# A change to a kernel

A Trainium2 kernel in raw Bass. Each change is traced through the code before it is run; then its result is given, and at the end why.

## The inputs

From the reference program:

~~~python
D_MODEL = 1024
BATCH = 1
SEQ = 256
DEPTH = 1
DEC_BATCH = 8
DEC_SEQ = 8
PAST_LEN = 2048
PAGE_SIZE = 128
N_BRANCH = 4
BRANCH_W = D_MODEL // 4
POOL_WINDOWS = (2, 4, 8, 16)
POOL_GROUPS = len(POOL_WINDOWS)
POOL_GW = BRANCH_W // POOL_GROUPS
POOL_HIST = max(POOL_WINDOWS) - 1
CONF_WIDTH = 31
CONF_HIST = CONF_WIDTH - 1
SCONV_WIDTH = 3
SCONV_HIST = SCONV_WIDTH - 1
CHUNK = 128
SGU_HEADS = 4
SGU_HW = BRANCH_W // SGU_HEADS
N_GROUPS = 4
EXPERTS_PER_GROUP = 8
N_EXPERTS = N_GROUPS * EXPERTS_PER_GROUP
TOP_K = 2
D_EXPERT = D_MODEL // 4
RMS_EPS = 1e-6
LN_EPS = 1e-5
COLS = (BRANCH_W, 2 * BRANCH_W, 3 * BRANCH_W, 2 * BRANCH_W, N_BRANCH * D_MODEL)
IN_COLS = sum(COLS)
SPLITS = [sum(COLS[:i + 1]) for i in range(len(COLS) - 1)]
kernel_name = 'hybrid_pool_conv_sgu_hmoe_step'
~~~

The reference program's inputs, by name, type and shape:

~~~text
x_prompt: float32 [1, 256, 1024]
x_sample: float32 [8, 8, 1024]
state_pool: float32 [1, 8, 15, 256]
state_conv: float32 [1, 8, 30, 256]
state_sconv: float32 [1, 8, 2, 256]
norm1_g: float32 [1, 1024]
w_in: float32 [1, 1024, 6144]
pool_w: float32 [1, 4, 64, 64]
pool_scale: float32 [1, 256]
conf_dw: float32 [1, 31, 256]
conf_dw_b: float32 [1, 256]
conf_ln_g: float32 [1, 256]
conf_ln_b: float32 [1, 256]
sconv_w: float32 [1, 3, 256]
sgu_ln_g: float32 [1, 256]
sgu_ln_b: float32 [1, 256]
sgu_ws: float32 [1, 4, 128, 128]
sgu_b: float32 [1, 4, 128]
w_branch: float32 [1, 4, 256, 1024]
w_out: float32 [1, 1024, 1024]
norm2_g: float32 [1, 1024]
router_g: float32 [1, 1024, 4]
router_g_b: float32 [1, 4]
router_e: float32 [1, 1024, 32]
router_e_b: float32 [1, 32]
w_gate: float32 [1, 32, 1024, 256]
w_up: float32 [1, 32, 1024, 256]
w_down: float32 [1, 32, 256, 1024]
final_g: float32 [1024]
~~~

## The kernel

This version passes the check below. Parts that the changes do not touch are left out, as marked.

~~~python
from contextlib import ExitStack
import concourse.bass as bass
from concourse import mybir
F32 = mybir.dt.float32
F32R = mybir.dt.float32r
I32 = mybir.dt.int32
ALU = mybir.AluOpType
ACT = mybir.ActivationFunctionType
AX_X = mybir.AxisListType.X
P = 128
D = 1024
KT = D // P
NPR, NB, NS = 256, 8, 8
NSM = NB * NS
T = NPR + NSM
TILES = ((0, 128), (128, 128), (256, 64))
NT = len(TILES)
# ... lines 18 to 20 left out
HP, HC, HS = 15, 30, 2
CW, SW = 31, 3
WINDOWS = (2, 4, 8, 16)
# ... lines 24 to 38 stand in the diff
LS = HS + NPR
EP, EC, ES = LP + NB * (HP + NS), LC + NB * (HC + NS), LS + NB * (HS + NS)
PRM = dict(dw=0, dwb=31, lng=32, lnb=33, sw=34, vg=37, vb=38, ps=39)
NPRM = 40
def build(nc, a, o):
# ... lines 44 to 47 left out
    def sem(name):
        if name not in sems:
            sems[name] = ctx.enter_context(nc.semaphore(name))
        return sems[name]
    class Steps:
        def __init__(self, eng, name):
            self.eng, self.sem, self.n = eng, sem(name), 0
        def step(self, ins):
            self.n += 1
# ... lines 57 to 65 stand in the diff
    before = sb("before", [P, P])
    ones = sb("ones", [P, P])
    mean_w = sb("mean_w", [P, P])
    g2b = sb("g2b", [P, D])
    gfb = sb("gfb", [P, D])
# ... lines 71 to 74 left out
    ss = sb("ss", [P, NT])
    ms = sb("ms", [P, NT])
    root = sb("root", [P, NT])
    rstd = sb("rstd", [P, NT])
    epsb = sb("epsb", [P, 1])
    banks = [ctx.enter_context(nc.psum_tensor(f"bank{i}", [P, 512], F32)) for i in range(8)]
    mixer = ExitStack()
    def pa(name, shape, dt=F32):
        return sb(name, shape, dt, mixer)
# ... lines 84 to 86 left out
    brh = pa("brh", [P, NBR * CT, T], F32R)
    brl = pa("brl", [P, NBR * CT, T], F32R)
    merged = pa("merged", [P, KT, T])
    raw = [pa(f"raw{q}", [P, KT + CT, CH]) for q in range(2)]
    wh = [pa(f"wh{q}", [P, KT + CT, CH], F32R) for q in range(2)]
    wl = [pa(f"wl{q}", [P, KT + CT, CH], F32R) for q in range(2)]
# ... lines 93 to 99 stand in the diff
    conv_rows = pa("conv_rows", [NB * HC // 2, 2, BW])
    sconv_rows = pa("sconv_rows", [NB * HS, BW])
    ws_rows = pa("ws_rows", [P, 4, P])
    wsT = pa("wsT", [P, 4, P])
    wsS = pa("wsS", [NSM, 4, NSM])
    bS = pa("bS", [P, CT, P])
# ... lines 106 to 125 left out
    moe = ExitStack()
    def pb(name, shape, dt=F32):
# ... lines 128 to 142 stand in the diff
    gsh = pb("gsh", [P, NT, NG])
    geq = pb("geq", [P, NT, NG])
# ... lines 145 to 148 left out
    lem = pb("lem", [P, NT, NE])
    eqm = pb("eqm", [P, NT, NE])
    oh = [pb(f"oh{w}", [P, NT, NE]) for w in range(2)]
    topv = [pb(f"topv{w}", [P, NT]) for w in range(2)]
# ... lines 153 to 175 stand in the diff
    w_br3 = a["w_branch"][0].rearrange("b (k p) n -> p (b k) n", p=P)
    x_rows = [a["x_prompt"][0, 0:128, :], a["x_prompt"][0, 128:256, :],
              a["x_sample"].rearrange("b s d -> (b s) d")]
    y_rows = [o["y_prompt"][0, 0:128, :], o["y_prompt"][0, 128:256, :],
              o["y_sample"].rearrange("b s d -> (b s) d")]
    w_gate4 = a["w_gate"][0].rearrange("e (p k) f -> e p k f", k=KT)
    w_up4 = a["w_up"][0].rearrange("e (p k) f -> e p k f", k=KT)
    w_down4 = a["w_down"][0].rearrange("e (p k) d -> e p k d", k=FK)
    def seg(ext, base, hist):
        return ext[:, :, base:base + NB * (hist + NS)].rearrange("p c (b s) -> p c b s", b=NB)
    def smp(ap):
        return ap[:, :, NPR:T].rearrange("p c (b s) -> p c b s", b=NB)
    N_SMALL = 8 + 3 + 1 + 4
    N_SMALL2 = 6
    raw_in = [sem("raw_in0"), sem("raw_in1")]
# ... lines 191 to 196 stand in the diff
        for t, (_, n) in enumerate(TILES):
            sp.dma_start(x_tok[0:n, t, :], x_rows[t]).then_inc(x_in[t], 16)
        sp.dma_start(g1b[:, :], a["norm1_g"][0:1, :].to_broadcast([P, D])).then_inc(sem("g1_in"), 16)
# ... lines 200 to 222 left out
        sp.wait_ge(sem("const_done"), 3)
# ... lines 224 to 226 left out
        for c in range(2, N_PROJ):
            sp.wait_ge(sem("lo_done"), c - 1)
            load_plain(c)
            if c == 3:
                s2 = sem("small2_in")
                sp.dma_start(g2b[:, :], a["norm2_g"][0:1, :].to_broadcast([P, D])).then_inc(s2, 16)
                sp.dma_start(gfb[:, :], a["final_g"].rearrange("(u d) -> u d", u=1).to_broadcast([P, D])).then_inc(s2, 16)
                sp.dma_start(rg[:, :, :], a["router_g"][0].rearrange("(p k) g -> p k g", k=KT)).then_inc(s2, 16)
                sp.dma_start(re[:, :, :], a["router_e"][0].rearrange("(p k) g -> p k g", k=KT)).then_inc(s2, 16)
                sp.dma_start(rb[:, 0:NG], a["router_g_b"][0:1, :].to_broadcast([P, NG])).then_inc(s2, 16)
                sp.dma_start(rb[:, NG:NG + NE], a["router_e_b"][0:1, :].to_broadcast([P, NE])).then_inc(s2, 16)
                sp.dma_start(o["pool_s"][0, :, 0:HP - NS, :],
# ... lines 239 to 249 stand in the diff
                sp.wait_ge(sem("lo_done"), i * 4 + (N_PROJ + m - 1))
                sp.dma_start(raw[q][:, 0:KT, :],
                             w_in3[:, :, bass.ds(i * D + (N_PROJ + m) * CH, CH)]).then_inc(raw_in[q], 16)
                sp.dma_start(raw[q][:, KT:KT + CT, :],
                             w_br3[:, bass.ds(i * CT, CT), m * CH:(m + 1) * CH]).then_inc(wbr_in[q], 16)
        for c in range(FIRST_OUT, FIRST_OUT + N_OUT):
            sp.wait_ge(sem("lo_done"), c - 1)
            load_plain(c)
            if c == FIRST_OUT + 1:
                sp.wait_ge(sem("v_tok_done"), 2)
                sp.dma_start(o["sguv_p"][0, 0], v_tok[:, 1, :]).then_inc(sem("out_dma"), 16)
                sp.dma_start(o["sguv_s"][0].rearrange("b s c -> (b s) c"),
                             v_tok[0:NSM, 2, :]).then_inc(sem("out_dma"), 16)
                sp.wait_ge(sem("tail_done"), 2)
                sp.dma_start(o["pool_p"][0, 0], tail_sb[32 - HP:32, 0, :]).then_inc(sem("out_dma"), 16)
                sp.dma_start(o["conv_p"][0, 0], tail_sb[32 - HC:32, 1, :]).then_inc(sem("out_dma"), 16)
                sp.dma_start(o["sconv_p"][0, 0], tail_sb[32 - HS:32, 2, :]).then_inc(sem("out_dma"), 16)
                sp.dma_start(tail_dram.rearrange("x r c -> r x c"),
                             tail_sb[32:TAIL, :, :]).then_inc(sem("tail_out"), 16)
# ... lines 269 to 275 stand in the diff
                e = p * 2 + j
                sp.dma_start(wgu[s][j][:, 0, :, :], w_gate4[e]).then_inc(sem(f"wgu_in{s}"), 16)
                sp.dma_start(wgu[s][j][:, 1, :, :], w_up4[e]).then_inc(sem(f"wgu_in{s}"), 16)
# ... lines 279 to 303 stand in the diff
            with sp.Fori(0, NE) as e:
                sp.wait_ge(sem("ov_free"), e + 1)
# ... lines 306 to 319 stand in the diff
        g = nc.gpsimd
        const = sem("const_done")
        g.memset(ss[:, :], 1.0)
        g.memset(epsb[:, :], LN_EPS)
        g.memset(pw[:, :, :], 0.0).then_inc(const, 1)
        g.memset(ident[:, :], 0.0).then_inc(const, 1)
        pool.wait_ge(const, 2)
        g.affine_select(out=ident[:, :], in_=ident[:, :], compare_op=ALU.not_equal, fill=1.0, base=0,
                        pattern=[[-1, P]], channel_multiplier=1).then_inc(const, 1)
        g.memset(before[:, :], 1.0).then_inc(const, 1)
        g.iota(invc[:, :, :], pattern=[[0, CT], [1, NPR]], base=1, channel_multiplier=0,
               allow_small_or_imprecise_dtypes=True)
        pool.wait_ge(const, 4)
        g.affine_select(out=before[:, :], in_=before[:, :], compare_op=ALU.is_gt, fill=0.0, base=0,
# ... lines 334 to 340 stand in the diff
        g.memset(zext[:, :, 0:HS], 0.0).then_inc(const, 1)
        def lo(c, q, kn):
            pool.wait_ge(sem("hi_done"), c + 1)
            g.tensor_tensor(wl[q][:, 0:kn, :], raw[q][:, 0:kn, :], wh[q][:, 0:kn, :].bitcast(F32),
                            ALU.subtract).then_inc(sem("lo_done"), 1)
# ... lines 346 to 348 left out
        g.affine_select(out=ws_rows[:, :, :], in_=ws_rows[:, :, :], compare_op=ALU.is_ge, fill=0.0, base=0,
                        pattern=[[0, 4], [-1, P]], channel_multiplier=1).then_inc(sem("ws_masked"), 1)
# ... lines 351 to 357 left out
        g.tensor_copy(rw[:, :, NG:NG + NE], re[:, :, :]).then_inc(sem("rw_done"), 1)
# ... lines 359 to 365 left out
        pool.wait_ge(sem("out_dma"), 16 * 7)
        pool.wait_ge(sem("tail_out"), 16)
        g.iota(iog[:, :, :], pattern=[[0, NT], [1, NG]], base=-NG, channel_multiplier=0,
# ... lines 369 to 427 stand in the diff
        pe.wait_ge(sem("const_done"), 3)
        for u in range(2 * NT):
            t, h = u // 2, u % 2
            n = TILES[t][1]
# ... lines 432 to 532 left out
        def gate_tile(i, j, extra=None):
            q, cols = (j // 2) % 2, slice((j % 2) * P, (j % 2 + 1) * P)
# ... lines 535 to 575 left out
            pe.wait_ge(sem("n2_done"), t + 1)
# ... lines 577 to 585 left out
        for t, (t0, n) in enumerate(TILES):
# ... lines 587 to 591 left out
        for t in range(NT):
            for u in range(t + 1):
                last = mm(banks[7][:, t * NE:(t + 1) * NE], (before if u == t else ones)[:, :], both[:, u, :],
                          start=(u == 0), stop=(u == t))
# ... lines 596 to 637 stand in the diff
                        q = 64 * j
                        last = mm(psY[half][q:q + 64, :], hhT[s][:, k, q:q + 64],
# ... lines 640 to 657 stand in the diff
            with pe.Fori(0, NE) as e:
                pe.wait_ge(sem("ov_in"), e * 48 + 48)
                for t, (t0, n) in enumerate(TILES):
                    pe.wait_ge(sem("ov_acc"), e * NT + (t + 1))
                    for k in range(KT):
                        last = mm(psG[0][0:n, :].rearrange("p (w f) -> p w f", w=2), xn2T[:, k, t0:t0 + n],
                                  wgu[0][0][:, :, k, :], start=(k == 0), stop=(k == KT - 1))
                    last.then_inc(sem("ov_gu"), 1)
                    pe.wait_ge(sem("ov_h"), e * NT + (t + 1))
# ... lines 667 to 669 left out
                    pe.wait_ge(sem("ov_hte"), e * NT + (t + 1))
                    for half in range(2):
                        for k in range(FK):
                            last = mm(psY[half][0:n, :], hhT[0][:, k, 0:n],
# ... lines 674 to 679 stand in the diff
        act.wait_ge(sem("const_done"), 1)
        for t, (_, n) in enumerate(TILES):
# ... lines 682 to 684 left out
            f(junk[0:n, :], x_tok[0:n, t, :], ACT.Square, accum_out=ss[0:n, t:t + 1]).then_inc(sem("x_sq"), 1)
        act.wait_ge(sem("x_ms"), 1)
        f(root[:, :], ms[:, :], ACT.Sqrt).then_inc(sem("x_root"), 1)
        def hi(c, q, kn):
            act.wait_ge(raw_in[q], (c - q) // 2 * 16 + 16 if isinstance(c, int) else c * 8 + (16 - 8 * q))
# ... lines 690 to 695 left out
        for u in range(2 * NT):
            t, h = u // 2, u % 2
            t0, n = TILES[t]
# ... lines 699 to 708 left out
                act.wait_ge(sem("const_done"), 6)
# ... lines 710 to 780 left out
        for t, (_, n) in enumerate(TILES):
# ... lines 782 to 784 left out
            else:
                act.wait_ge(sem("wo_mm"), NT * N_OUT)
                act.wait_ge(sem("out_dma"), 16 * 7)
                act.wait_ge(sem("tail_out"), 16)
            f(junk2[0:n, :], x_tok[0:n, t, :], ACT.Square, accum_out=ss[0:n, t:t + 1]).then_inc(sem("n2_sq"), 1)
# ... lines 790 to 847 stand in the diff
        own = Steps(dve, "dve_step")
        def mean_square(ready, count, done):
            dve.wait_ge(sem(ready), count)
            v.tensor_scalar(ms[:, :], ss[:, :], 1.0 / D, RMS_EPS, ALU.mult, ALU.add).then_inc(sem(done), 1)
        mean_square("x_sq", NT, "x_ms")
# ... lines 853 to 856 left out
        for t, (_, n) in enumerate(TILES):
            v.scalar_tensor_tensor(xs[0:n, t, :], x_tok[0:n, t, :], rstd[0:n, t:t + 1], g1b[0:n, :],
                                   ALU.mult, ALU.mult).then_inc(sem("xs_done"), 1)
        for u in range(2 * NT):
            t, h = u // 2, u % 2
            t0, n = TILES[t]
# ... lines 863 to 866 left out
        dve.wait_ge(sem("const_done"), 6)
# ... lines 868 to 874 left out
        dve.wait_ge(sem("const_done"), 6)
# ... lines 876 to 1030 left out
        for c in range(N_OUT):
            for t, (_, n) in enumerate(TILES):
                dve.wait_ge(sem("wo_mm"), NT * c + t + 1)
                xc = x_tok[0:n, t, c * CH:(c + 1) * CH]
                v.tensor_tensor(xc, xc, banks[3 * (c % 2) + t][0:n, 0:CH], ALU.add).then_inc(sem("wo_add"), 1)
        mean_square("n2_sq", NT, "n2_ms")
        dve.wait_ge(sem("n2_root"), 1)
# ... lines 1038 to 1040 left out
        dve.wait_ge(sem("out_dma"), 16 * 7)
        dve.wait_ge(sem("tail_out"), 16)
        for t, (_, n) in enumerate(TILES):
            v.scalar_tensor_tensor(xn2[0:n, t, :], x_tok[0:n, t, :], rstd[0:n, t:t + 1], g2b[0:n, :],
                                   ALU.mult, ALU.mult).then_inc(sem("n2_done"), 1)
        for t, (t0, n) in enumerate(TILES):
# ... lines 1047 to 1049 left out
        def op(ins):
            own.step(ins)
            own.last()
        def wide(x, n):
            return x.unsqueeze(2).to_broadcast([P, NT, n])
        dve.wait_ge(sem("lg_mm"), 1)
        dve.wait_ge(sem("moe_const"), 1)
# ... lines 1057 to 1081 left out
        v.tensor_tensor(both[:, :, :], oh[0][:, :, :], oh[1][:, :, :], ALU.add).then_inc(sem("both_done"), 1)
        v.tensor_tensor(tidx[:, :], topv[1][:, :], topv[0][:, :], ALU.subtract).then_inc(sem("tdiff_done"), 1)
        dve.wait_ge(sem("rt_exp"), 2)
        op(v.tensor_reduce(psel[:, :], gex[:, :, :], axis=AX_X, op=ALU.add))
        v.reciprocal(psel[:, :], psel[:, :])
        op(v.tensor_scalar(tw[0][:, :], ex[:, :], 1.0, None, ALU.add))
# ... lines 1088 to 1145 stand in the diff
            v.memset(ovs[:, :], 0.0).then_inc(sem("ov_free"), 1)
            v.memset(ov_cw[:, :], 0.0).then_inc(sem("ov_acc"), 1)
            with dve.Fori(0, NE) as e:
                dve.wait_ge(sem("ov_acc"), e * NT + 1)
                v.tensor_copy(ov_cw[:, :], cwo[:, :, e]).then_inc(sem("ov_cw"), 1)
                dve.wait_ge(sem("ov_cw"), e + 1)
# ... lines 1152 to 1174 stand in the diff
        'conf_dw', 'conf_dw_b', 'conf_ln_g', 'conf_ln_b', 'sconv_w', 'sgu_ln_g', 'sgu_ln_b', 'sgu_ws', 'sgu_b',
        'w_branch', 'w_out', 'norm2_g', 'router_g', 'router_g_b', 'router_e', 'router_e_b', 'w_gate', 'w_up',
# ... lines 1177 to 1197 left out
~~~

## The check

Each version is built for the chip and then run in the instruction-level simulator with its race detector on. The run must end, and the outputs must be finite and agree with the reference within bounds. A version can fail by a data race, a semaphore race, a deadlock, NaN or inf, wrong values, a read of memory that it has not written, or a refusal by the build. The simulator fills memory that was never written with NaN and refuses most reads of bytes that still belong to an earlier tile.

## Change 1, to the kernel above

~~~diff
--- before.py
+++ after.py
@@ -24,15 +24,17 @@
 NG, EG = 4, 8
 NE = NG * EG
 PAIRS = NE // 2
+QE = 4
+QUADS = NE // QE
 F = 256
 FK = F // P
 CAP = 64
+QS = QE * CAP
 CH = 256
 N_PROJ = 2048 // CH
 N_GATE = NBR * D // CH
 N_OUT = D // CH
 TAIL = 96
-BIG = 1.0e6
 RMS_EPS, LN_EPS = 1e-6, 1e-5
 LP = HP + NPR
 LC = HC + NPR
@@ -57,9 +59,6 @@
             ins.then_inc(self.sem, 1)
         def last(self):
             self.eng.wait_ge(self.sem, self.n)
-    xn2_dram = nc.dram_tensor("xn2_rows", (T, D), F32).ap()
-    rec_dram = nc.dram_tensor("slot_records", (NE * CAP, 4), F32).ap()
-    y_dram = nc.dram_tensor("expert_rows", (2 * T, D), F32).ap()
     tail_dram = nc.dram_tensor("state_tail_rows", (3, NSM, BW), F32).ap()
     x_tok = sb("x_tok", [P, NT, D])
     ident = sb("ident", [P, P])
@@ -93,7 +92,6 @@
     sig = [pa(f"sig{q}", [P, T]) for q in range(2)]
     prod = [pa(f"prod{q}", [P, T]) for q in range(2)]
     g1b = pa("g1b", [P, D])
-    zrow = pa("zrow", [P, 512])
     prm_rows = pa("prm_rows", [NPRM, BW])
     prm = pa("prm", [P, CT, NPRM])
     pool_rows = pa("pool_rows", [NB * HP, BW])
@@ -128,15 +126,19 @@
         return sb(name, shape, dt, moe)
     wgu = [[pb(f"wgu{s}{j}", [P, 2, KT, F]) for j in range(2)] for s in range(2)]
     wd = [[pb(f"wd{s}{j}", [P, FK, D]) for j in range(2)] for s in range(2)]
-    xn2 = pb("xn2", [P, NT, D])
     xn2T = pb("xn2T", [P, KT, T])
-    xg = [pb(f"xg{s}", [P, D]) for s in range(2)]
-    xgT = [pb(f"xgT{s}", [P, KT, P]) for s in range(2)]
+    xnh = pb("xnh", [P, NT, D], F32R)
+    xnl = pb("xnl", [P, NT, D], F32R)
+    xgT = pb("xgT", [P, KT, QS])
+    onehot = pb("onehot", [P, NT, QE, CAP], F32R)
+    onehot_s = pb("onehot_s", [P, NT, QE, CAP], F32R)
+    slot_tok = pb("slot_tok", [P, 2, T], F32R)
+    slot_w = pb("slot_w", [P, 2])
+    yl = pb("yl", [P, 2, D], F32R)
     sg = [pb(f"sg{s}", [P, F]) for s in range(2)]
     hh = [pb(f"hh{s}", [P, F]) for s in range(2)]
     hhT = [pb(f"hhT{s}", [P, FK, P]) for s in range(2)]
-    yy = [pb(f"yy{s}", [P, D]) for s in range(2)]
-    junk2 = xgT[0][:, :, :].rearrange("p k t -> p (k t)")
+    junk2 = xgT[:, :, :].rearrange("p k t -> p (k t)")[:, 0:D]
     lgt = pb("lgt", [P, NT, NG + NE])
     iog = pb("iog", [P, NT, NG])
     ioe = pb("ioe", [P, NT, NE])
@@ -153,23 +155,19 @@
     tidx = pb("tidx", [P, NT])
     tw = [pb(f"tw{w}", [P, NT]) for w in range(2)]
     both = pb("both", [P, NT, NE])
-    posx = pb("posx", [P, NT, NE])
+    pos = pb("pos", [P, NT, NE])
     over = pb("over", [P, NT, NE])
-    ebase = pb("ebase", [P, NT, NE])
+    cwt = pb("cwt", [P, NT, NE])
     cwo = pb("cwo", [P, NT, NE])
     rtmp = pb("rtmp", [P, NT, NE])
-    slotf = [pb(f"slotf{w}", [P, NT]) for w in range(2)]
-    sloti = [pb(f"sloti{w}", [P, NT], I32) for w in range(2)]
-    rec = pb("rec", [P, NT, 2, 4])
-    recz = pb("recz", [P, PAIRS, 4])
-    recs = pb("recs", [P, PAIRS, 4])
-    tok_i = pb("tok_i", [P, PAIRS], I32)
-    row_i = pb("row_i", [P, PAIRS], I32)
+    slot_no = pb("slot_no", [P, CAP])
     ovs = pb("ovs", [P, 1])
     flag_i = pb("flag_i", [P, 1], I32)
     ov_cw = pb("ov_cw", [P, NT])
-    ytk = [wgu[t // 2][t % 2][:, :, :, :].rearrange("p w k f -> p (w k f)")[:, 0:2 * D] for t in range(NT)]
     ex = pb("ex", [P, NT])
+    with nc.sbuf_tensor("xn2", [P, NT, D], F32) as xn2:
+        pass
+    yh = pb("yh", [P, 2, D], F32R)
     moe.close()
     w_in3 = a["w_in"][0].rearrange("(k p) n -> p k n", p=P)
     w_out3 = a["w_out"][0].rearrange("(k p) n -> p k n", p=P)
@@ -191,6 +189,14 @@
     wbr_in = [sem("wbr_in0"), sem("wbr_in1")]
     x_in = [sem(f"x_in{t}") for t in range(NT)]
     FIRST_OUT = N_PROJ + N_GATE
+    ring = banks[0:3]
+    psG = banks[3:5]
+    psT = banks[5]
+    psY = banks[6:8]
+    BACK = [(t, half) for t in range(NT) for half in range(2)]
+    IN_BANK = (0, 1, 2, 0)
+    BACK_BANK = (1, 2, 0, 1, 2, 0)
+    TURN_BANK = (1, 2)
     block = ctx.enter_context(nc.Block())
     @block.sync
     def _(sp):
@@ -239,11 +245,6 @@
                              a["state_pool"][0, :, NS:HP, :]).then_inc(sem("out_dma"), 16)
                 sp.dma_start(o["conv_s"][0, :, 0:HC - NS, :],
                              a["state_conv"][0, :, NS:HC, :]).then_inc(sem("out_dma"), 16)
-            if c == 5:
-                sp.wait_ge(sem("const_done"), 6)
-                for r in range(5):
-                    sp.dma_start(y_dram[r * P:(r + 1) * P, :].rearrange("p (h d) -> p h d", h=2),
-                                 zrow[:, :].unsqueeze(1).to_broadcast([P, 2, 512])).then_inc(sem("zero_out"), 16)
         with sp.Fori(0, NBR) as i:
             for m in range(4):
                 q = m % 2
@@ -269,7 +270,6 @@
         sp.wait_ge(sem("wo_mm"), NT * N_OUT)
         sp.wait_ge(sem("out_dma"), 16 * 7)
         sp.wait_ge(sem("tail_out"), 16)
-        sp.wait_ge(sem("zero_out"), 16 * 5)
         sp.wait_ge(sem("wsS_in"), 16 * NB)
         def load_pair(p, s):
             for j in range(2):
@@ -279,25 +279,30 @@
         def load_down(p, s):
             for j in range(2):
                 sp.dma_start(wd[s][j][:, :, :], w_down4[p * 2 + j]).then_inc(sem(f"wd_in{s}"), 16)
-        for p in range(2):
-            load_pair(p, p)
-            load_down(p, p)
-            if p == 0:
-                sp.dma_start(o["pool_s"][0, :, HP - NS:HP, :],
-                             tail_dram[0].rearrange("(b s) c -> b s c", b=NB)).then_inc(sem("out_dma"), 16)
-                sp.dma_start(o["conv_s"][0, :, HC - NS:HC, :],
-                             tail_dram[1].rearrange("(b s) c -> b s c", b=NB)).then_inc(sem("out_dma"), 16)
-                sp.dma_start(o["sconv_s"][0],
-                             tail_dram[2].rearrange("(b s) c -> b s c", b=NB)[:, NS - HS:NS, :]).then_inc(sem("out_dma"), 16)
-        with sp.Fori(1, PAIRS // 2) as i:
-            for s in range(2):
-                sp.wait_ge(sem("gu_mm"), i * 2 + (s - 1))
-                for j in range(2):
-                    sp.dma_start(wgu[s][j][:, 0, :, :], w_gate4[i * 4 + (2 * s + j)]).then_inc(sem(f"wgu_in{s}"), 16)
-                    sp.dma_start(wgu[s][j][:, 1, :, :], w_up4[i * 4 + (2 * s + j)]).then_inc(sem(f"wgu_in{s}"), 16)
-                sp.wait_ge(sem("dn_mm"), i * 2 + (s - 1))
-                for j in range(2):
-                    sp.dma_start(wd[s][j][:, :, :], w_down4[i * 4 + (2 * s + j)]).then_inc(sem(f"wd_in{s}"), 16)
+        load_pair(0, 0)
+        load_pair(1, 1)
+        load_down(0, 0)
+        sp.dma_start(o["pool_s"][0, :, HP - NS:HP, :],
+                     tail_dram[0].rearrange("(b s) c -> b s c", b=NB)).then_inc(sem("out_dma"), 16)
+        sp.dma_start(o["conv_s"][0, :, HC - NS:HC, :],
+                     tail_dram[1].rearrange("(b s) c -> b s c", b=NB)).then_inc(sem("out_dma"), 16)
+        sp.dma_start(o["sconv_s"][0],
+                     tail_dram[2].rearrange("(b s) c -> b s c", b=NB)[:, NS - HS:NS, :]).then_inc(sem("out_dma"), 16)
+        def load_quad(i):
+            sp.wait_ge(sem("gu_mm"), i * 2 + 1)
+            load_pair(i * 2 + 2, 0)
+            if not isinstance(i, int):
+                sp.wait_ge(sem("dn_mm"), i * 2)
+            load_down(i * 2 + 1, 1)
+            sp.wait_ge(sem("gu_mm"), i * 2 + 2)
+            load_pair(i * 2 + 3, 1)
+            sp.wait_ge(sem("dn_mm"), i * 2 + 1)
+            load_down(i * 2 + 2, 0)
+        load_quad(0)
+        with sp.Fori(1, QUADS - 1) as i:
+            load_quad(i)
+        sp.wait_ge(sem("dn_mm"), PAIRS - 2)
+        load_down(PAIRS - 1, 1)
         sp.wait_ge(sem("flag_ready"), 1)
         flag = sp.value_load(flag_i[0:1, 0:1], min_val=0, max_val=2 * T)
         with sp.If(flag > 0):
@@ -306,14 +311,10 @@
                 sp.dma_start(wgu[0][0][:, 0, :, :], w_gate4[e]).then_inc(sem("ov_in"), 16)
                 sp.dma_start(wgu[0][0][:, 1, :, :], w_up4[e]).then_inc(sem("ov_in"), 16)
                 sp.dma_start(wd[0][0][:, :, :], w_down4[e]).then_inc(sem("ov_in"), 16)
-        for s in range(2):
-            sp.wait_ge(sem(f"y_out{s}"), 16 * PAIRS // 2)
-        for t, (t0, n) in enumerate(TILES):
-            sp.dma_start(ytk[t][0:n, :],
-                         y_dram[2 * t0:2 * (t0 + n), :].rearrange("(t w) d -> t (w d)", w=2)).then_inc(sem(f"yt_in{t}"), 16)
+            sp.wait_ge(sem("ov_free"), NE + 1)
         for t, (_, n) in enumerate(TILES):
             sp.wait_ge(sem("y_done"), t + 1)
-            sp.dma_start(y_rows[t], ytk[t][0:n, 0:D]).then_inc(sem("out_dma"), 16)
+            sp.dma_start(y_rows[t], x_tok[0:n, t, :]).then_inc(sem("out_dma"), 16)
         sp.wait_ge(sem("out_dma"), 16 * (7 + 3 + NT))
     @block.gpsimd
     def _(pool):
@@ -334,7 +335,6 @@
                         pattern=[[1, P]], channel_multiplier=-1).then_inc(const, 1)
         g.memset(ones[:, :], 1.0)
         g.memset(mean_w[:, :], 1.0 / BW)
-        g.memset(zrow[:, :], 0.0)
         g.memset(wsS[:, :, :], 0.0)
         g.memset(pext[:, :, 0:HP], 0.0)
         g.memset(cext[:, :, 0:HC], 0.0)
@@ -369,59 +369,13 @@
                allow_small_or_imprecise_dtypes=True)
         g.iota(ioe[:, :, :], pattern=[[0, NT], [1, NE]], base=-NE, channel_multiplier=0,
                allow_small_or_imprecise_dtypes=True)
-        g.iota(ebase[:, :, :], pattern=[[0, NT], [1, PAIRS], [CAP * PAIRS, 2]], base=0, channel_multiplier=0,
+        g.iota(slot_no[:, :], pattern=[[1, CAP]], base=0, channel_multiplier=0,
                allow_small_or_imprecise_dtypes=True)
-        for w in range(2):
-            g.iota(rec[:, :, w, 0], pattern=[[2 * P, NT]], base=w, channel_multiplier=2,
-                   allow_small_or_imprecise_dtypes=True)
-            g.iota(rec[:, :, w, 2], pattern=[[P, NT]], base=0, channel_multiplier=1,
-                   allow_small_or_imprecise_dtypes=True)
-        g.memset(rec[:, :, :, 3], 0.0)
-        g.memset(recz[:, :, 0:1], BIG)
-        g.memset(recz[:, :, 1:2], 0.0)
-        g.memset(recz[:, :, 2:3], BIG)
-        g.memset(recz[:, :, 3:4], 0.0)
-        g.memset(lgt[:, :, :], 0.0)
-        g.memset(xg[0][:, :], 0.0)
-        g.memset(xg[1][:, :], 0.0).then_inc(sem("moe_const"), 1)
-        pool.wait_ge(sem("moe_const"), 1)
-        pool.dma_start(rec_dram.rearrange("(p r) c -> p r c", p=P), recz[:, :, :]).then_inc(sem("rec_init"), 16)
-        pool.wait_ge(sem("rec_init"), 16)
-        pool.wait_ge(sem("rec_ready"), 1)
-        for w in range(2):
-            for t, (_, n) in enumerate(TILES):
-                pool.indirect_dma_start(
-                    out=rec_dram, out_offset=bass.IndirectOffsetOnAxis(ap=sloti[w][0:n, t:t + 1], axis=0),
-                    in_=rec[0:n, t, w, :], in_offset=None, bounds_check=NE * CAP - 1,
-                    oob_is_err=False).then_inc(sem("rec_out"), 16)
-        pool.wait_ge(sem("rec_out"), 16 * 2 * NT)
-        pool.dma_start(recs[:, :, :], rec_dram.rearrange("(p r) c -> p r c", p=P)).then_inc(sem("rec_in"), 16)
-        pool.wait_ge(sem("rec_in"), 16)
-        g.tensor_copy(tok_i[:, :], recs[:, :, 2])
-        g.tensor_copy(row_i[:, :], recs[:, :, 0]).then_inc(sem("idx_ready"), 1)
-        pool.wait_ge(sem("idx_ready"), 1)
-        pool.wait_ge(sem("xn2_out"), 16 * NT)
-        pool.wait_ge(sem("zero_out"), 16 * 5)
-        def gather(p):
-            if p >= 2:
-                pool.wait_ge(sem("xt_mm"), p - 1)
-            pool.indirect_dma_start(
-                out=xg[p % 2][:, :], out_offset=None, in_=xn2_dram,
-                in_offset=bass.IndirectOffsetOnAxis(ap=tok_i[:, p:p + 1], axis=0),
-                bounds_check=T - 1, oob_is_err=False).then_inc(sem(f"xg_in{p % 2}"), 16)
-        def scatter(p):
-            pool.wait_ge(sem("ye_act"), p + 1)
-            pool.wait_ge(sem("ye_dve"), p + 1)
-            pool.indirect_dma_start(
-                out=y_dram, out_offset=bass.IndirectOffsetOnAxis(ap=row_i[:, p:p + 1], axis=0),
-                in_=yy[p % 2][:, :], in_offset=None, bounds_check=2 * T - 1,
-                oob_is_err=False).then_inc(sem(f"y_out{p % 2}"), 16)
-        gather(0)
-        gather(1)
-        for p in range(PAIRS):
-            if p + 2 < PAIRS:
-                gather(p + 2)
-            scatter(p)
+        g.memset(lgt[:, :, :], 0.0).then_inc(sem("moe_const"), 1)
+        for t, (_, n) in enumerate(TILES):
+            pool.wait_ge(sem("xn_hi"), t + 1)
+            g.tensor_tensor(xnl[0:n, t, :], xn2[0:n, t, :], xnh[0:n, t, :].bitcast(F32),
+                            ALU.subtract).then_inc(sem("xn_lo"), 1)
     @block.tensor
     def _(pe):
         mm, tr = nc.tensor.matmul, nc.tensor.transpose
@@ -596,42 +550,57 @@
         last.then_inc(sem("cum_mm"), 1)
         pe.wait_ge(sem("ovs_done"), 1)
         mm(banks[7][:, 256:257], ones[:, :], ovs[:, :], start=True, stop=True).then_inc(sem("ovs_mm"), 1)
-        psX = banks[0], banks[1]
-        psG = banks[2], banks[3]
-        psT = banks[4]
-        psY = banks[5], banks[6]
-        def rows_in(p, s):
-            pe.wait_ge(sem(f"xg_in{s}"), xg_target(p, s))
-            if not (isinstance(p, int) and p == 0):
-                pe.wait_ge(sem("xe_done"), p)
-            for k in range(KT):
-                last = tr(psX[k // 4][:, (k % 4) * P:(k % 4 + 1) * P], xg[s][:, k:D:KT], ident[:, :])
-            last.then_inc(sem("xt_mm"), 1)
-        def xg_target(p, s):
-            return 16 * (p // 2 + 1) if isinstance(p, int) else p * 8 + (16 - 8 * s)
-        def gate_up(p, s):
-            pe.wait_ge(sem("xe_done"), p + 1)
-            pe.wait_ge(sem(f"wgu_in{s}"), xg_target(p, s) * 4)
+        def rows_in(i):
+            pe.wait_ge(sem("g_built"), i + 1)
+            for u in range(4):
+                if not (isinstance(i, int) and i == 0):
+                    if u == 0:
+                        pe.wait_ge(sem("xg_done"), i * 4)
+                    elif u == 3:
+                        pe.wait_ge(sem("xg_done"), i * 4 + 1)
+                elif u == 3:
+                    pe.wait_ge(sem("xg_done"), 1)
+                for j in range(2):
+                    k = 2 * u + j
+                    out = ring[IN_BANK[u]][:, j * QS:(j + 1) * QS]
+                    for t, (_, n) in enumerate(TILES):
+                        slots = onehot[0:n, t, :, :].rearrange("p e c -> p (e c)")
+                        mm(out, xnh[0:n, t, k:D:KT], slots, start=(t == 0), stop=False)
+                        last = mm(out, xnl[0:n, t, k:D:KT], slots, start=False, stop=(t == NT - 1))
+                last.then_inc(sem("ga_mm"), 1)
+        def weights_in(i):
+            pe.wait_ge(sem("cwt_done"), 1)
+            for m in range(2):
+                for t, (_, n) in enumerate(TILES):
+                    slots = onehot[0:n, t, 2 * m:2 * m + 2, :].rearrange("p e c -> p (e c)").bitcast(F32)
+                    last = mm(psT[:, 256 + 2 * m:258 + 2 * m], slots, cwt[0:n, t, bass.ds(i * QE + 2 * m, 2)],
+                              start=(t == 0), stop=(t == NT - 1))
+            last.then_inc(sem("cw_mm"), 1)
+        def gate_up(p, s, i):
+            pe.wait_ge(sem("xg_done"), i * 4 + 4)
+            pe.wait_ge(sem(f"wgu_in{s}"), i * 64 + 64)
             if not (isinstance(p, int) and p < 2):
                 pe.wait_ge(sem("h_done"), p - 1)
             for k in range(KT):
                 for j in range(2):
                     q = 64 * j
-                    last = mm(psG[s][q:q + 64, :].rearrange("p (w f) -> p w f", w=2), xgT[s][:, k, q:q + 64],
+                    last = mm(psG[s][q:q + 64, :].rearrange("p (w f) -> p w f", w=2),
+                              xgT[:, k, (2 * s + j) * CAP:(2 * s + j + 1) * CAP],
                               wgu[s][j][:, :, k, :], start=(k == 0), stop=(k == KT - 1), tile_position=(0, q))
             last.then_inc(sem("gu_mm"), 1)
-        def down(p, s):
+        def turn_hidden(p, s, i):
             pe.wait_ge(sem("h_done"), p + 1)
+            pe.wait_ge(sem("cw_ev"), i + 1)
             if not (isinstance(p, int) and p == 0):
                 pe.wait_ge(sem("hte_done"), p)
             for k in range(FK):
                 last = tr(psT[:, k * P:(k + 1) * P], hh[s][:, k:F:FK], ident[:, :])
             last.then_inc(sem("ht_mm"), 1)
+        def down(p, s, i):
             pe.wait_ge(sem("hte_done"), p + 1)
-            pe.wait_ge(sem(f"wd_in{s}"), xg_target(p, s) * 2)
+            pe.wait_ge(sem(f"wd_in{s}"), i * 32 + 32)
             if not (isinstance(p, int) and p == 0):
-                pe.wait_ge(sem("ye_act"), p)
-                pe.wait_ge(sem("ye_dve"), p)
+                pe.wait_ge(sem("yl_done"), p * 2)
             for half in range(2):
                 for k in range(FK):
                     for j in range(2):
@@ -640,18 +609,60 @@
                                   wd[s][j][:, k, half * 512:(half + 1) * 512],
                                   start=(k == 0), stop=(k == FK - 1), tile_position=(0, q))
             last.then_inc(sem("dn_mm"), 1)
-        rows_in(0, 0)
-        gate_up(0, 0)
-        with pe.Fori(0, PAIRS // 2 - 1) as i:
-            for m in (1, 2):
-                rows_in(i * 2 + m, m % 2)
-                gate_up(i * 2 + m, m % 2)
-                down(i * 2 + (m - 1), (m - 1) % 2)
-        rows_in(PAIRS - 1, 1)
-        gate_up(PAIRS - 1, 1)
-        down(PAIRS - 2, 0)
-        down(PAIRS - 1, 1)
+        def back(i, after):
+            pe.wait_ge(sem("yl_done"), i * 4 + 4)
+            pe.wait_ge(sem("st_ev"), i * 2 + 2)
+            for u, (t, half) in enumerate(BACK):
+                t0, n = TILES[t]
+                if u >= 3:
+                    pe.wait_ge(sem("sc_add"), i * 6 + (u - 2))
+                elif after == "rows":
+                    pe.wait_ge(sem("xg_done"), i * 4 + (10 + u))
+                out = ring[BACK_BANK[u]][0:n, :]
+                for m in range(2):
+                    for y, first in ((yh, True), (yl, False)):
+                        last = mm(out, slot_tok[:, m, t0:t0 + n], y[:, m, half * 512:(half + 1) * 512],
+                                  start=(m == 0 and first), stop=(m == 1 and not first))
+                last.then_inc(sem("sc_mm"), 1)
+        def turn_slots(i):
+            pe.wait_ge(sem("gs_built"), i + 1)
+            for m in range(2):
+                if isinstance(i, int) and i == 0:
+                    pe.wait_ge(sem("xg_done"), 4 + 2 + m)
+                else:
+                    pe.wait_ge(sem("sc_add"), i * 6)
+                for t, (t0, n) in enumerate(TILES):
+                    last = tr(ring[TURN_BANK[m]][:, t0:t0 + n],
+                              onehot_s[0:n, t, 2 * m:2 * m + 2, :].rearrange("p e c -> p (e c)").bitcast(F32),
+                              ident[0:n, 0:n])
+                last.then_inc(sem("st_mm"), 1)
+        def quad(i):
+            first, end = isinstance(i, int) and i == 0, isinstance(i, int) and i == QUADS - 1
+            if not first:
+                turn_hidden(i * 2 - 1, 1, i)
+            gate_up(i * 2, 0, i)
+            if not first:
+                down(i * 2 - 1, 1, i - 1)
+            gate_up(i * 2 + 1, 1, i)
+            turn_hidden(i * 2, 0, i)
+            if not end:
+                rows_in(i + 1)
+                pe.wait_ge(sem("hte_done"), i * 2 + 1)
+                weights_in(i + 1)
+            if not first:
+                back(i - 1, None if end else "rows")
+            down(i * 2, 0, i)
+            turn_slots(i)
+        pe.wait_ge(sem("xn_lo"), NT)
+        rows_in(0)
+        weights_in(0)
         pe.wait_ge(sem("flag_ready"), 1)
+        quad(0)
+        with pe.Fori(1, QUADS - 1) as i:
+            quad(i)
+        quad(QUADS - 1)
+        turn_hidden(PAIRS - 1, 1, QUADS - 1)
+        down(PAIRS - 1, 1, QUADS - 1)
         flag = pe.value_load(flag_i[0:1, 0:1], min_val=0, max_val=2 * T)
         with pe.If(flag > 0):
             pe.wait_ge(sem("ov_free"), 1)
@@ -674,6 +685,7 @@
                                       wd[0][0][:, k, half * 512:(half + 1) * 512],
                                       start=(k == 0), stop=(k == FK - 1))
                     last.then_inc(sem("ov_dn"), 1)
+        back(QUADS - 1, None)
     @block.scalar
     def _(act):
         f = nc.scalar.activation
@@ -790,58 +802,65 @@
         act.wait_ge(sem("n2_ms"), 1)
         f(root[:, :], ms[:, :], ACT.Sqrt).then_inc(sem("n2_root"), 1)
         for t, (t0, n) in enumerate(TILES):
-            act.wait_ge(sem("n2_done"), t + 1)
-            act.dma_start(xn2_dram[t0:t0 + n, :], xn2[0:n, t, :]).then_inc(sem("xn2_out"), 16)
-        for t, (t0, n) in enumerate(TILES):
             act.wait_ge(sem("n2T_mm"), 2 * t + 1)
             f(xn2T[:, 0:4, t0:t0 + n], banks[2 * t][:, :].rearrange("p (k c) -> p k c", c=P)[:, :, 0:n],
               ACT.Copy).then_inc(sem("n2T_act"), 1)
+        for t, (_, n) in enumerate(TILES):
+            f(xnh[0:n, t, :], xn2[0:n, t, :], ACT.Copy).then_inc(sem("xn_hi"), 1)
         act.wait_ge(sem("gsh_done"), 1)
         f(gex[:, :, :], gsh[:, :, :], ACT.Exp).then_inc(sem("rt_exp"), 1)
         act.wait_ge(sem("tdiff_done"), 1)
         f(ex[:, :], tidx[:, :], ACT.Exp).then_inc(sem("rt_exp"), 1)
-        def rows_out(p, s):
-            act.wait_ge(sem("xt_mm"), p + 1)
-            if not (isinstance(p, int) and p < 2):
-                act.wait_ge(sem("gu_mm"), p - 1)
-            f(xgT[s][:, 0:4, :], banks[0][:, :].rearrange("p (k c) -> p k c", c=P), ACT.Copy)
-            f(xgT[s][:, 4:8, :], banks[1][:, :].rearrange("p (k c) -> p k c", c=P), ACT.Copy).then_inc(sem("xe_done"), 1)
+        def rows_out(i):
+            for u in range(4):
+                act.wait_ge(sem("ga_mm"), i * 4 + (u + 1))
+                f(xgT[:, 2 * u:2 * u + 2, :], ring[IN_BANK[u]][:, :].rearrange("p (k c) -> p k c", k=2),
+                  ACT.Copy).then_inc(sem("xg_done"), 1)
         def silu(p, s):
             act.wait_ge(sem("gu_mm"), p + 1)
             if not (isinstance(p, int) and p < 2):
                 act.wait_ge(sem("h_done"), p - 1)
-            f(sg[s][:, :], banks[2 + s][:, 0:F], ACT.Silu).then_inc(sem("sg_done"), 1)
-        def y_out(p, s):
+            f(sg[s][:, :], psG[s][:, 0:F], ACT.Silu).then_inc(sem("sg_done"), 1)
+        def y_high(p, s):
             act.wait_ge(sem("dn_mm"), p + 1)
-            if not (isinstance(p, int) and p < 2):
-                act.wait_ge(sem(f"y_out{s}"), p * 8 - 8 * s)
-            f(yy[s][:, 0:512], banks[5][:, :], ACT.Copy).then_inc(sem("ye_act"), 1)
-        act.wait_ge(sem("n2_root"), 1)
-        rows_out(0, 0)
-        silu(0, 0)
-        with act.Fori(0, PAIRS // 2 - 1) as i:
+            for half in range(2):
+                f(yh[:, s, half * 512:(half + 1) * 512], psY[half][:, :], ACT.Copy).then_inc(sem("yh_done"), 1)
+        def slots_out(i):
             for m in range(2):
-                rows_out(i * 2 + (m + 1), (m + 1) % 2)
-                silu(i * 2 + (m + 1), (m + 1) % 2)
-                y_out(i * 2 + m, m)
-        rows_out(PAIRS - 1, 1)
-        silu(PAIRS - 1, 1)
-        y_out(PAIRS - 2, 0)
-        y_out(PAIRS - 1, 1)
+                act.wait_ge(sem("st_mm"), i * 2 + (m + 1))
+                f(slot_tok[:, m, :], ring[TURN_BANK[m]][:, 0:T], ACT.Copy).then_inc(sem("st_ev"), 1)
+        def quad(i):
+            first, end = isinstance(i, int) and i == 0, isinstance(i, int) and i == QUADS - 1
+            silu(i * 2, 0)
+            if not first:
+                y_high(i * 2 - 1, 1)
+            silu(i * 2 + 1, 1)
+            if not end:
+                rows_out(i + 1)
+            y_high(i * 2, 0)
+            slots_out(i)
+        rows_out(0)
+        act.wait_ge(sem("xn_lo"), NT)
+        quad(0)
+        with act.Fori(1, QUADS - 1) as i:
+            quad(i)
+        quad(QUADS - 1)
+        y_high(PAIRS - 1, 1)
         act.wait_ge(sem("flag_ready"), 1)
         flag = act.value_load(flag_i[0:1, 0:1], min_val=0, max_val=2 * T)
         with act.If(flag > 0):
             with act.Fori(0, NE) as e:
                 for t, (_, n) in enumerate(TILES):
                     act.wait_ge(sem("ov_gu"), e * NT + (t + 1))
-                    f(sg[0][0:n, :], banks[2][0:n, 0:F], ACT.Silu).then_inc(sem("ov_sg"), 1)
+                    f(sg[0][0:n, :], psG[0][0:n, 0:F], ACT.Silu).then_inc(sem("ov_sg"), 1)
         for t, (_, n) in enumerate(TILES):
-            act.wait_ge(sem("f_add"), t + 1)
+            act.wait_ge(sem("sc_add"), 6 * (QUADS - 1) + 2 * t + 2)
             if t:
                 act.wait_ge(sem("f_sq"), t)
             f(junk2[0:n, :], x_tok[0:n, t, :], ACT.Square, accum_out=ss[0:n, t:t + 1]).then_inc(sem("f_sq"), 1)
-        act.wait_ge(sem("f_ms"), 1)
-        f(root[:, :], ms[:, :], ACT.Sqrt).then_inc(sem("f_root"), 1)
+        for t in range(NT):
+            act.wait_ge(sem("f_ms"), t + 1)
+            f(root[:, t:t + 1], ms[:, t:t + 1], ACT.Sqrt).then_inc(sem("f_root"), 1)
     @block.vector
     def _(dve):
         v = nc.vector
@@ -1088,58 +1107,79 @@
         op(v.reciprocal(tw[0][:, :], tw[0][:, :]))
         op(v.tensor_tensor(tw[0][:, :], tw[0][:, :], psel[:, :], ALU.mult))
         op(v.tensor_tensor(tw[1][:, :], tw[0][:, :], ex[:, :], ALU.mult))
-        for w in range(2):
-            v.tensor_copy(rec[:, :, w, 1], tw[w][:, :])
+        op(v.tensor_tensor(cwt[:, :, :], oh[0][:, :, :], wide(tw[0][:, :], NE), ALU.mult))
+        op(v.tensor_tensor(rtmp[:, :, :], oh[1][:, :, :], wide(tw[1][:, :], NE), ALU.mult))
+        v.tensor_tensor(cwt[:, :, :], cwt[:, :, :], rtmp[:, :, :], ALU.add).then_inc(sem("cwt_done"), 1)
         dve.wait_ge(sem("cum_mm"), 1)
         cum = banks[7][:, 0:NT * NE].rearrange("p (t e) -> p t e", t=NT)
-        v.tensor_scalar(over[:, :, :], cum, float(CAP), None, ALU.is_ge)
-        op(v.scalar_tensor_tensor(posx[:, :, :], cum, float(PAIRS), ebase[:, :, :], ALU.mult, ALU.add))
-        op(v.scalar_tensor_tensor(posx[:, :, :], over[:, :, :], BIG, posx[:, :, :], ALU.mult, ALU.add))
-        for w in range(2):
-            op(v.tensor_tensor(rtmp[:, :, :], oh[w][:, :, :], posx[:, :, :], ALU.mult))
-            op(v.tensor_reduce(slotf[w][:, :], rtmp[:, :, :], axis=AX_X, op=ALU.add))
-            last = v.tensor_copy(sloti[w][:, :], slotf[w][:, :])
-        last.then_inc(sem("rec_ready"), 1)
-        op(v.tensor_tensor(over[:, :, :], over[:, :, :], both[:, :, :], ALU.mult))
+        op(v.scalar_tensor_tensor(pos[:, :, :], cum, 1.0, both[:, :, :], ALU.add, ALU.mult))
+        op(v.tensor_scalar(pos[:, :, :], pos[:, :, :], 1.0, None, ALU.subtract))
+        def one_hot(out, i, done):
+            v.tensor_tensor(out[:, :, :, :], pos[:, :, bass.ds(i * QE, QE)].unsqueeze(3).to_broadcast([P, NT, QE, CAP]),
+                            slot_no[:, :].unsqueeze(1).unsqueeze(1).to_broadcast([P, NT, QE, CAP]),
+                            ALU.is_equal).then_inc(sem(done), 1)
+        one_hot(onehot, 0, "g_built")
+        op(v.tensor_scalar(over[:, :, :], pos[:, :, :], float(CAP), None, ALU.is_ge))
         v.tensor_reduce(ovs[:, :], over[:, :, :].rearrange("p t e -> p (t e)"), axis=AX_X, op=ALU.add).then_inc(sem("ovs_done"), 1)
-        op(v.tensor_tensor(cwo[:, :, :], oh[0][:, :, :], wide(tw[0][:, :], NE), ALU.mult))
-        op(v.tensor_tensor(rtmp[:, :, :], oh[1][:, :, :], wide(tw[1][:, :], NE), ALU.mult))
-        op(v.tensor_tensor(cwo[:, :, :], cwo[:, :, :], rtmp[:, :, :], ALU.add))
-        op(v.tensor_tensor(cwo[:, :, :], cwo[:, :, :], over[:, :, :], ALU.mult))
+        dve.wait_ge(sem("cwt_done"), 1)
+        op(v.tensor_tensor(cwo[:, :, :], cwt[:, :, :], over[:, :, :], ALU.mult))
         dve.wait_ge(sem("ovs_mm"), 1)
         v.tensor_copy(flag_i[0:1, :], banks[7][0:1, 256:257]).then_inc(sem("flag_ready"), 1)
+        def weights_out(i):
+            dve.wait_ge(sem("cw_mm"), i + 1)
+            w2 = psT[:, 256:260].rearrange("p (m e) -> p m e", m=2)
+            v.tensor_copy(slot_w[0:64, :], w2[0:64, :, 0])
+            v.tensor_copy(slot_w[64:128, :], w2[64:128, :, 1]).then_inc(sem("cw_ev"), 1)
         def hidden(p, s):
             dve.wait_ge(sem("sg_done"), p + 1)
             if not (isinstance(p, int) and p < 2):
                 dve.wait_ge(sem("ht_mm"), p - 1)
-            v.scalar_tensor_tensor(hh[s][:, :], sg[s][:, :], recs[:, bass.ds(p, 1), 1].rearrange("p u -> p u"),
-                                   banks[2 + s][:, F:2 * F], ALU.mult, ALU.mult).then_inc(sem("h_done"), 1)
+            v.scalar_tensor_tensor(hh[s][:, :], sg[s][:, :], slot_w[:, s:s + 1],
+                                   psG[s][:, F:2 * F], ALU.mult, ALU.mult).then_inc(sem("h_done"), 1)
         def hidden_T(p, s):
             dve.wait_ge(sem("ht_mm"), p + 1)
-            if not (isinstance(p, int) and p < 2):
-                dve.wait_ge(sem("dn_mm"), p - 1)
-            v.tensor_copy(hhT[s][:, :, :], banks[4][:, 0:FK * P].rearrange("p (k c) -> p k c", k=FK)).then_inc(sem("hte_done"), 1)
-        def y_half(p, s):
-            dve.wait_ge(sem("dn_mm"), p + 1)
-            if not (isinstance(p, int) and p < 2):
-                dve.wait_ge(sem(f"y_out{s}"), p * 8 - 8 * s)
-            v.tensor_copy(yy[s][:, 512:D], banks[6][:, :]).then_inc(sem("ye_dve"), 1)
-        dve.wait_ge(sem("idx_ready"), 1)
-        hidden(0, 0)
-        for p in range(2):
-            hidden_T(p, p)
-            y_half(p, p)
-            hidden(p + 1, (p + 1) % 2)
-        with dve.Fori(1, PAIRS // 2 - 1) as i:
-            for m in range(2):
-                hidden_T(i * 2 + m, m)
-                y_half(i * 2 + m, m)
-                hidden(i * 2 + (m + 1), (m + 1) % 2)
-        hidden_T(PAIRS - 2, 0)
-        y_half(PAIRS - 2, 0)
-        hidden(PAIRS - 1, 1)
+            v.tensor_copy(hhT[s][:, :, :], psT[:, 0:FK * P].rearrange("p (k c) -> p k c", k=FK)).then_inc(sem("hte_done"), 1)
+        def y_low(p, s):
+            for half in range(2):
+                dve.wait_ge(sem("yh_done"), p * 2 + (half + 1))
+                cols = slice(half * 512, (half + 1) * 512)
+                v.tensor_tensor(yl[:, s, cols], psY[half][:, :], yh[:, s, cols].bitcast(F32),
+                                ALU.subtract).then_inc(sem("yl_done"), 1)
+        def add_back(i, u):
+            t, half = BACK[u]
+            n = TILES[t][1]
+            dve.wait_ge(sem("sc_mm"), i * 6 + (u + 1))
+            xc = x_tok[0:n, t, half * 512:(half + 1) * 512]
+            v.tensor_tensor(xc, xc, ring[BACK_BANK[u]][0:n, :], ALU.add).then_inc(sem("sc_add"), 1)
+        def quad(i):
+            first, end = isinstance(i, int) and i == 0, isinstance(i, int) and i == QUADS - 1
+            if not first:
+                hidden_T(i * 2 - 1, 1)
+                dve.wait_ge(sem("st_mm"), i * 2)
+            one_hot(onehot_s, i, "gs_built")
+            if not end:
+                dve.wait_ge(sem("cw_mm"), i + 1)
+                one_hot(onehot, i + 1, "g_built")
+            dve.wait_ge(sem("cw_ev"), i + 1)
+            hidden(i * 2, 0)
+            if not first:
+                y_low(i * 2 - 1, 1)
+            hidden(i * 2 + 1, 1)
+            hidden_T(i * 2, 0)
+            if not end:
+                dve.wait_ge(sem("h_done"), i * 2 + 2)
+                weights_out(i + 1)
+            if not first:
+                for u in range(6):
+                    add_back(i - 1, u)
+            y_low(i * 2, 0)
+        weights_out(0)
+        quad(0)
+        with dve.Fori(1, QUADS - 1) as i:
+            quad(i)
+        quad(QUADS - 1)
         hidden_T(PAIRS - 1, 1)
-        y_half(PAIRS - 1, 1)
+        y_low(PAIRS - 1, 1)
         dve.wait_ge(sem("flag_ready"), 1)
         flag = dve.value_load(flag_i[0:1, 0:1], min_val=0, max_val=2 * T)
         with dve.If(flag > 0):
@@ -1152,23 +1192,22 @@
                 for t, (_, n) in enumerate(TILES):
                     dve.wait_ge(sem("ov_sg"), e * NT + (t + 1))
                     v.scalar_tensor_tensor(hh[0][0:n, :], sg[0][0:n, :], ov_cw[0:n, t:t + 1],
-                                           banks[2][0:n, F:2 * F], ALU.mult, ALU.mult).then_inc(sem("ov_h"), 1)
+                                           psG[0][0:n, F:2 * F], ALU.mult, ALU.mult).then_inc(sem("ov_h"), 1)
                     dve.wait_ge(sem("ov_ht"), e * NT + (t + 1))
                     v.tensor_copy(hhT[0][:, :, 0:n],
-                                  banks[4][:, 0:FK * P].rearrange("p (k c) -> p k c", k=FK)[:, :, 0:n]).then_inc(sem("ov_hte"), 1)
+                                  psT[:, 0:FK * P].rearrange("p (k c) -> p k c", k=FK)[:, :, 0:n]).then_inc(sem("ov_hte"), 1)
                     dve.wait_ge(sem("ov_dn"), e * NT + (t + 1))
-                    v.tensor_tensor(x_tok[0:n, t, 0:512], x_tok[0:n, t, 0:512], banks[5][0:n, :], ALU.add)
-                    v.tensor_tensor(x_tok[0:n, t, 512:D], x_tok[0:n, t, 512:D], banks[6][0:n, :], ALU.add).then_inc(sem("ov_acc"), 1)
+                    v.tensor_tensor(x_tok[0:n, t, 0:512], x_tok[0:n, t, 0:512], psY[0][0:n, :], ALU.add)
+                    v.tensor_tensor(x_tok[0:n, t, 512:D], x_tok[0:n, t, 512:D], psY[1][0:n, :], ALU.add).then_inc(sem("ov_acc"), 1)
                 v.memset(ovs[:, :], 0.0).then_inc(sem("ov_free"), 1)
+        for u in range(6):
+            add_back(QUADS - 1, u)
         for t, (_, n) in enumerate(TILES):
-            dve.wait_ge(sem(f"yt_in{t}"), 16)
-            op(v.tensor_tensor(x_tok[0:n, t, :], x_tok[0:n, t, :], ytk[t][0:n, 0:D], ALU.add))
-            v.tensor_tensor(x_tok[0:n, t, :], x_tok[0:n, t, :], ytk[t][0:n, D:2 * D], ALU.add).then_inc(sem("f_add"), 1)
-        mean_square("f_sq", NT, "f_ms")
-        dve.wait_ge(sem("f_root"), 1)
-        op(v.reciprocal(rstd[:, :], root[:, :]))
-        for t, (_, n) in enumerate(TILES):
-            v.scalar_tensor_tensor(ytk[t][0:n, 0:D], x_tok[0:n, t, :], rstd[0:n, t:t + 1], gfb[0:n, :],
+            dve.wait_ge(sem("f_sq"), t + 1)
+            v.tensor_scalar(ms[:, t:t + 1], ss[:, t:t + 1], 1.0 / D, RMS_EPS, ALU.mult, ALU.add).then_inc(sem("f_ms"), 1)
+            dve.wait_ge(sem("f_root"), t + 1)
+            op(v.reciprocal(rstd[:, t:t + 1], root[:, t:t + 1]))
+            v.scalar_tensor_tensor(x_tok[0:n, t, :], x_tok[0:n, t, :], rstd[0:n, t:t + 1], gfb[0:n, :],
                                    ALU.mult, ALU.mult).then_inc(sem("y_done"), 1)
     ctx.close()
 _INS = ['x_prompt', 'x_sample', 'state_pool', 'state_conv', 'state_sconv', 'norm1_g', 'w_in', 'pool_w', 'pool_scale',
~~~

### Trace

1. Hunks in order.
 - Constants: QE=4, QUADS=8, QS=256. BIG, zrow and three DRAM scratch tensors go.
 - Moe buffers: xnh, xnl, one xgT, onehot, onehot_s, slot_tok, slot_w and yl enter. yh is placed over the released xn2. xg, yy, rec*, slot*, ytk go. junk2 becomes a view of xgT.
 - Banks: ring 0-2, psG 3-4, psT 5, psY 6-7.
 - SP: `load_quad`, a different load order, y stored from x_tok.
 - Pool: iota of slot_no, xnl, no indirect DMA.
 - PE: `rows_in`, `weights_in`, `turn_hidden`, `down`, `back`, `turn_slots`.
 - ACT: xnh, `rows_out`, `y_high`, `slots_out`, final norm per tile.
 - DVE: cwt, pos, `one_hot`, `weights_out`, `y_low`, `add_back`, per-tile tail.

2. Space, per partition. wgu 65536, wd 32768, xn2T 10240, xnh+xnl 24576, xgT 8192, onehots 6144, slot_tok 2560, slot_w 8, yl 8192, sg/hh/hhT 6144, xn2 12288: 176648. Small routing tiles add about 5500. The printed persistent tiles are 22528, and the router rows about 2600. That is near 207400 against about 208 KiB usable (the Trainium skill, SBUF). Some lines are left out, so the sum is approximate, but it fits.

3. Who still needs xn2 when yh overwrites it? Readers are PE transposes, the ACT copy to xnh and the Pool subtraction. ACT executes `act.wait_ge(sem("xn_lo"), NT)` before quad(0), and `y_high` waits on dn_mm, which PE raises long after its transposes. Does ACT read xn2 before it is written, now that its n2_done wait is gone? The preceding loop waits n2T_mm 5, and PE transposes tile 2 only after n2_done 3. Ordered.

4. Routing arithmetic. pos = (cum+1)*both-1, so an unselected entry is -1 and matches no slot; a selected one gives its exclusive rank. Ranks of 64 or more match nothing and enter `over`. cwo = cwt*over. Each dependent DVE op goes through `op`, or through `dve.wait_ge(sem("cwt_done"), 1)`. slot_no comes from Pool under moe_const, which DVE awaited. Rows n and above of onehot are never read, since PE takes `0:n`.

5. Operand rules. onehot's compare has three free dimensions per operand, both inputs at partition 0. Float32r operands (xnh, xnl, onehot, slot_tok, yh, yl) are each written under that dtype; transposes and cwt matmuls use `.bitcast(F32)` with fp32 partners. Every output fits one bank: 2×256 columns in rows_in, 512 in back. rows_in's second start flag in a bank follows the first group's stop, so clearing the bits harms nothing.

6. Ring in rows_in(0): banks 0,1,2,0; u=3 waits xg_done 1. rows_in(1): u=0 waits 4, u=3 waits 5. For rows_in(4), in quad(3), banks 1 and 2 last held turn_slots(2), and no st_ev wait is printed there. Is that a race with ACT's slots_out(2)? turn_hidden(6) before it waits h_done 7, which needs silu(6), which ACT issues after slots_out(2) on its strict FIFO queue. Bank 0 last held back(1), whose adds turn_slots(2) awaited by sc_add 12. Both are ordered.

7. back(2) in quad(3): waits xg_done 8+10+u = 18,19,20. rows_out(4) raises 17..20 for banks 0,1,2,0, so 18 frees bank 1, 19 bank 2, 20 bank 0. u=3..5 wait sc_add 13,14,15. back(6) in the last quad has no row wait: banks 1,2 are covered by st_ev 14, bank 0 by turn_slots(6)'s sc_add 36. back(7): st_ev 16, and turn_slots(7) waited sc_add 42. turn_slots(0) waits xg_done 6 and 7, exactly banks 1 and 2.

8. psT shared between transposes and weights. weights_in(i+1) follows hte_done 2i+1; turn_hidden waits cw_ev. In quad(3), turn_hidden(5) waits cw_ev 4, raised by weights_out(3) in DVE quad(2). slot_w is overwritten only after h_done 2i+2. onehot is rewritten after cw_mm, behind both readers in PE order; onehot_s after st_mm 2i. The first `slot_w` copy has no increment, but the second completes behind it on the in-order queue.

9. hidden_T lost its dn_mm wait. Could hhT[s] be overwritten under down(p-2)? It waits ht_mm p+1, and PE issues turn_hidden(p) after down(p-2) for both parities. PE matmuls complete in program order, so it is protected. xgT in rows_out(i+1) waits ga_mm, after both gate_ups. yh, yl: down(2i) follows back(i-1); down(p) waits yl_done 2p, which implies both banks were read. y_low takes a bank only after yh_done for that half, so ACT and DVE stay on different banks.

10. Deadlock walk, quad(0): gate_up 0 and 1, hidden, turn_hidden(0) with cw_ev 1, hidden_T, rows_in(1) with g_built 2, rows_out(1), weights_in(1), down(0), y_high, turn_slots(0), slots_out. Quad(1): turn_hidden(1) needs cw_ev 2 from weights_out(1), already issued by DVE in quad(0). hidden_T(1), st_mm 2, gate_up(2), down(1) with yl_done 2, y_high(1), y_low(1), gate_up(3): each producer precedes its consumer. Last: no rows, hidden_T(15), y_low(15) meet turn_hidden(15), down(15). No cycle appears.

11. SP loads. load_quad(0): gu_mm 1, pair 2; down 1 into the fresh slot; gu_mm 2, pair 3; dn_mm 1, down 2. load_quad(6) ends at pair 15 and down 14; then dn_mm 14 loads down 15, after down(13) released wd[1]. Counts: gate_up(2i) waits 64i+64; down(13) waits wd_in1 224 = seven loads. Agreement holds, and a semaphore's next load is issued only after its prior total was consumed.

12. Bank 7 held cum and the overflow sum; PE waits flag_ready before quad(0), so psY[1] is free. Overflow path: psG[0], psT and psY are awaited through ov_free after y_low(15), while ring, yh, yl and slot_tok stay untouched. Is the final ov add on tile 2 ordered before add_back(7,4)? PE's back u=3 waits sc_add 43, behind that add on DVE, and DVE later waits sc_mm 46. Ordered. PE lines 667-669 are left out; they keep their names.

13. Tail. ACT squares tile t after sc_add 42+2t+2; DVE overwrites x_tok only after f_sq t+1. ACT finishes its three squares before roots, needing only adds already issued. y_done gates each store.

14. Weighing. No fault was met. The riskiest access is rows_in's write of ring banks 1 and 2 without an st_ev wait, closed by `pe.wait_ge(sem("h_done"), p + 1)` in turn_hidden through ACT's queue order. Residual risk lies in SBUF space and unseen lines. The forecast is that the version should pass.

Verdict before the run: it passes the check (chance of passing: 82 in 100).

### Result

The version passed the check.

## Why change 1 passed

A near version failed with a data race:

~~~text
RaceCondition: Single-core race (core 0)
READ(xnl) without proper synchronization with prior op WRITE(xnl) which is Pool instruction #56, but this READ is only synchronized with Pool instructions through #55.
Prior Instruction I-411 :  PL TensorTensor wait:S[xn_hi]>=1 out=[dt.float32r@xnl_set:[[3072, 128], [1, 1024]]] in=[dt.float32@xn2_set:[[3072, 128], [1, 1024]], dt.float32@xnh_set:[[3072, 128], [1, 1024]]] op=AluOpType.subtract  update:S[xn_lo]++1
[cut]
~~~

From that version to this one:

~~~diff
--- before.py
+++ after.py
@@ -591,4 +591,5 @@
         def turn_hidden(p, s, i):
             pe.wait_ge(sem("h_done"), p + 1)
+            pe.wait_ge(sem("cw_ev"), i + 1)
             if not (isinstance(p, int) and p == 0):
                 pe.wait_ge(sem("hte_done"), p)
@@ -653,4 +654,5 @@
             down(i * 2, 0, i)
             turn_slots(i)
+        pe.wait_ge(sem("xn_lo"), NT)
         rows_in(0)
         weights_in(0)
@@ -660,5 +662,5 @@
             quad(i)
         quad(QUADS - 1)
-        turn_hidden(PAIRS - 1, 1, QUADS)
+        turn_hidden(PAIRS - 1, 1, QUADS - 1)
         down(PAIRS - 1, 1, QUADS - 1)
         flag = pe.value_load(flag_i[0:1, 0:1], min_val=0, max_val=2 * T)
~~~

The cross-engine handoff that the message names is `xnl`. Pool writes it in three subtractions, one per tile, each raising `xn_lo`. PE reads it in `rows_in(0)` as the second matmul of each pair.

Before its first read, `rows_in(0)` itself waits only on `g_built`, raised by DVE. DVE had waited on `moe_const`, so that path reaches Pool's `g.memset(lgt[:, :, :], 0.0)` and no Pool instruction after it. ACT's own `act.wait_ge(sem("xn_lo"), NT)` stands before its `quad(0)` and orders nothing for PE's first gather.

The near version shows this. The message names `WRITE(xnl)`, Pool instruction #56, waiting `S[xn_hi]>=1`, hence the tile 0 subtraction, and says the read is synchronized only through #55. The diff changes three lines; the one that bears on `xnl` is `pe.wait_ge(sem("xn_lo"), NT)` before `rows_in(0)`. With it, PE holds until all three increments land. It also covers `xnh`, since each subtraction first waits for `xn_hi`. Neither buffer is written again, so one wait serves all eight gathers.

The deciding rule is that engines run independently and meet only through semaphores, stated in the Trainium skill's architecture page and applied by the message. The ring, `psT` and `x_tok` handoffs close on printed waits too.

On a chip. No chip run of this version is shown, and a pass in the simulator leaves that open.

The trace in hindsight. The forecast was right. Steps 6 to 9 carried most of the verdict: the recount gives the same `xg_done` 18, 19, 20, `sc_add` 13 to 15, `st_ev` 14 and `cw_ev` 4.

There is a gap. Step 3 follows `xn2` and cites ACT's wait on `xn_lo`, yet no step asks who orders PE's first read of `xnl`. Step 14 therefore named ring banks 1 and 2 as riskiest and left the near version's place unexamined.

Step 2's space sum rested partly on left-out tiles, and step 12 on left-out overflow lines. The pass settles that the build found room. Whether the check's inputs took the overflow branch is not shown.

To carry over. When a change adds a buffer that one engine fills and another reads, find the wait on the reader's own path that reaches the last write. A wait by a third engine whose later work the reader does not wait for, or one that reaches only an earlier instruction of the writer, does not order the read.
